# Start-up path reworked: first weight chunk re-laid and loaded in quarters, x loaded from the scalar queue, and matmul and schedule order adjusted in the attention parts

A Trainium2 kernel in raw Bass, reviewed for correctness before it was run.

## The reference

~~~python
import math
import jax, jax.numpy as jnp
from jax import lax
import numpy as np
D_MODEL = 1024
BATCH = 1
SEQ = 256
DEPTH = 4
MEM_LEN = 256
N_MIXERS = 3
MIX_W = 3 * D_MODEL // 4
XATTN_HEADS = 4
XATTN_W = D_MODEL - MIX_W
XATTN_HD = XATTN_W // XATTN_HEADS
DA_HD = 64
DA_HEADS = MIX_W // (2 * DA_HD)
Q_BLOCK = 128
N_BUCKETS = 32
MAX_DISTANCE = 128
HG_DK = 128
HG_HEADS = MIX_W // HG_DK
HG_DV = MIX_W // HG_HEADS
HG_CHUNK = 64
CONV_W = 3
D_FF = ((8 * D_MODEL // 3 + 255) // 256) * 256
LN_EPS = 1e-5
ALPHA = (2 * DEPTH) ** 0.25
BETA = (8 * DEPTH) ** -0.25
N_ATTN = (DEPTH + 2) // 3
N_HGRN = (DEPTH + 1) // 3
N_CONV = DEPTH // 3
ATTN_IN = 3 * MIX_W + XATTN_W
HGRN_IN = 5 * MIX_W + XATTN_W
CONV_IN = 3 * MIX_W + XATTN_W
kernel_name = 'hybrid_diffattn_hgrn2_shortconv_encoder'
def _layer_norm(x, g, b):
    xf = x.astype(jnp.float32)
    xc = xf - jnp.mean(xf, -1, keepdims=True)
    var = jnp.mean(xc * xc, -1, keepdims=True)
    y = xc * lax.rsqrt(var + LN_EPS) * g.astype(jnp.float32) + b.astype(jnp.float32)
    return y.astype(x.dtype)
def _rms_norm(x, g):
    xf = x.astype(jnp.float32)
    y = xf * lax.rsqrt(jnp.mean(xf * xf, -1, keepdims=True) + LN_EPS)
    return (y * g.astype(jnp.float32)).astype(x.dtype)
def _dwconv3(x, w):
    xp = jnp.pad(x, ((0, 0), (1, 1), (0, 0)))
    return xp[:, :-2] * w[0] + xp[:, 1:-1] * w[1] + xp[:, 2:] * w[2]
def _t5_bucket(rel):
    half = N_BUCKETS // 2
    max_exact = half // 2
    ret = jnp.where(rel > 0, half, 0)
    n = jnp.abs(rel)
    nf = jnp.maximum(n, 1).astype(jnp.float32)
    large = max_exact + (jnp.log(nf / max_exact) / math.log(MAX_DISTANCE / max_exact)
                         * (half - max_exact)).astype(jnp.int32)
    large = jnp.minimum(large, half - 1)
    return ret + jnp.where(n < max_exact, n, large)
def _diff_attention(p, lam_params, subln, rel_bias, layer):
    b, s, _ = p.shape
    q, k, v = jnp.split(p, 3, axis=-1)
    q = q.reshape(b, s, DA_HEADS, 2, DA_HD) * (DA_HD ** -0.5)
    k = k.reshape(b, s, DA_HEADS, 2, DA_HD)
    v = v.reshape(b, s, DA_HEADS, 2 * DA_HD)
    lam_init = 0.8 - 0.6 * math.exp(-0.3 * layer)
    lp = lam_params.astype(jnp.float32)
    lam = jnp.exp(jnp.sum(lp[0] * lp[1])) - jnp.exp(jnp.sum(lp[2] * lp[3])) + lam_init
    n_blk = s // Q_BLOCK
    q_blocks = q.reshape(b, n_blk, Q_BLOCK, DA_HEADS, 2, DA_HD).transpose(1, 0, 2, 3, 4, 5)
    k_pos = jnp.arange(s, dtype=jnp.int32)
    table = rel_bias.astype(jnp.float32)
    def block(args):
        qb, blk = args
        q_pos = blk * Q_BLOCK + jnp.arange(Q_BLOCK, dtype=jnp.int32)
        bias = table[_t5_bucket(k_pos[None, :] - q_pos[:, None])].transpose(2, 0, 1)
        logits = jnp.einsum('bqhmd,bkhmd->bmhqk', qb, k).astype(jnp.float32) + bias
        probs = jax.nn.softmax(logits, axis=-1)
        w = (probs[:, 0] - lam * probs[:, 1]).astype(v.dtype)
        return jnp.einsum('bhqk,bkhe->bqhe', w, v)
    o = lax.map(block, (q_blocks, jnp.arange(n_blk, dtype=jnp.int32)))
    o = o.transpose(1, 0, 2, 3, 4).reshape(b, s, DA_HEADS, 2 * DA_HD)
    o = _rms_norm(o, subln) * (1.0 - lam_init)
    return o.reshape(b, s, MIX_W)
def _hgrn2(p, lower_bounds, norm_w, layer):
    b, s, _ = p.shape
    f32 = jnp.float32
    q, i, g, f_fw, f_bw = jnp.split(p, 5, axis=-1)
    lbw = jax.nn.softmax(lower_bounds.astype(f32), axis=0)
    lb = (jnp.cumsum(lbw, axis=0) - lbw[0])[layer][:, None, None, :]
    z = jnp.stack([f_fw, jnp.flip(f_bw, 1)]).astype(f32)
    log_f = jnp.logaddexp(jnp.log(lb), jnp.log1p(-lb) + jax.nn.log_sigmoid(z))
    k = -jnp.expm1(log_f)
    qd = jax.nn.silu(jnp.stack([q, jnp.flip(q, 1)]).astype(f32)) * (HG_DK ** -0.5)
    vd = jnp.stack([i, jnp.flip(i, 1)]).astype(f32)
    def to_chunks(t, d):
        return t.reshape(2 * b, s // HG_CHUNK, HG_CHUNK, HG_HEADS, d).transpose(1, 0, 3, 2, 4)
    mask = jnp.tril(jnp.ones((HG_CHUNK, HG_CHUNK), dtype=bool))
    def step(state, xs):
        qc, kc, vc, gc = xs
        cum = jnp.cumsum(gc, axis=2)
        rel = jnp.where(mask[:, :, None], cum[:, :, :, None, :] - cum[:, :, None, :, :], -jnp.inf)
        attn = jnp.einsum('nhtk,nhtsk,nhsk->nhts', qc, jnp.exp(rel), kc)
        o = attn @ vc + jnp.einsum('nhtk,nhkv->nhtv', qc * jnp.exp(cum), state)
        last = cum[:, :, -1:, :]
        state = (jnp.exp(last[:, :, 0, :])[..., None] * state
                 + jnp.einsum('nhsk,nhsv->nhkv', kc * jnp.exp(last - cum), vc))
        return state, o
    state0 = jnp.zeros((2 * b, HG_HEADS, HG_DK, HG_DV), f32)
    _, o = lax.scan(step, state0, (to_chunks(qd, HG_DK), to_chunks(k, HG_DK),
                                   to_chunks(vd, HG_DV), to_chunks(log_f, HG_DK)))
    o = o.transpose(1, 0, 3, 2, 4).reshape(2, b, s, HG_HEADS, HG_DV)
    o = o[0] + jnp.flip(o[1], 1)
    o = _rms_norm(o, norm_w.reshape(HG_HEADS, HG_DV)).reshape(b, s, MIX_W)
    return (o * jax.nn.silu(g.astype(f32))).astype(p.dtype)
def _short_conv(p, conv_w):
    gb, gc, h = jnp.split(p, 3, axis=-1)
    return gb * _dwconv3(gc * h, conv_w)
def _memory_attention(q, mem, w_kv):
    b, s, _ = q.shape
    m = mem.shape[1]
    km, vm = jnp.split(mem @ w_kv, 2, axis=-1)
    q = q.reshape(b, s, XATTN_HEADS, XATTN_HD) * (XATTN_HD ** -0.5)
    km = km.reshape(b, m, XATTN_HEADS, XATTN_HD)
    vm = vm.reshape(b, m, XATTN_HEADS, XATTN_HD)
    logits = jnp.einsum('bshd,bmhd->bhsm', q, km).astype(jnp.float32)
    probs = jax.nn.softmax(logits, axis=-1).astype(vm.dtype)
    return jnp.einsum('bhsm,bmhd->bshd', probs, vm).reshape(b, s, XATTN_W)
def _conv_ffn(x, w_up, w_conv, w_down):
    h = _dwconv3(x @ w_up, w_conv)
    a, v = jnp.split(h, 2, axis=-1)
    return (jax.nn.silu(a) * v) @ w_down
def setup_inputs(seed: int = 0) -> dict:
    key = jax.random.key(seed)
    ks = jax.random.split(key, 18)
    def nrm(k, shape, scale):
        return jax.random.normal(k, shape, jnp.float32) * scale
    return {
        'x': nrm(ks[0], (BATCH, SEQ, D_MODEL), 1.0),
        'mem': nrm(ks[1], (BATCH, MEM_LEN, D_MODEL), 1.0),
        'rel_bias': nrm(ks[2], (N_BUCKETS, DA_HEADS), 0.5),
        'attn_w_in': nrm(ks[3], (N_ATTN, D_MODEL, ATTN_IN), D_MODEL ** -0.5),
        'attn_lambda': nrm(ks[4], (N_ATTN, 4, DA_HD), 0.1),
        'attn_subln': 1.0 + nrm(ks[5], (N_ATTN, 2 * DA_HD), 0.02),
        'hgrn_w_in': nrm(ks[6], (N_HGRN, D_MODEL, HGRN_IN), D_MODEL ** -0.5),
        'hgrn_lower_bound': 1.0 + nrm(ks[7], (DEPTH, 2, MIX_W), 0.1),
        'hgrn_norm': 1.0 + nrm(ks[8], (N_HGRN, MIX_W), 0.02),
        'conv_w_in': nrm(ks[9], (N_CONV, D_MODEL, CONV_IN), D_MODEL ** -0.5),
        'conv_w': nrm(ks[10], (N_CONV, CONV_W, MIX_W), CONV_W ** -0.5),
        'mem_w_kv': nrm(ks[11], (DEPTH, D_MODEL, 2 * XATTN_W), D_MODEL ** -0.5),
        'w_o': nrm(ks[12], (DEPTH, D_MODEL, D_MODEL), BETA * D_MODEL ** -0.5),
        'ln_gain': 1.0 + nrm(ks[13], (DEPTH, 2, D_MODEL), 0.02),
        'ln_bias': nrm(ks[14], (DEPTH, 2, D_MODEL), 0.02),
        'ffn_w_up': nrm(ks[15], (DEPTH, D_MODEL, 2 * D_FF), D_MODEL ** -0.5),
        'ffn_conv': nrm(ks[16], (DEPTH, CONV_W, 2 * D_FF), CONV_W ** -0.5),
        'ffn_w_down': nrm(ks[17], (DEPTH, D_FF, D_MODEL), BETA * D_FF ** -0.5),
    }
def reference(x, mem, rel_bias, attn_w_in, attn_lambda, attn_subln, hgrn_w_in,
              hgrn_lower_bound, hgrn_norm, conv_w_in, conv_w, mem_w_kv, w_o,
              ln_gain, ln_bias, ffn_w_up, ffn_conv, ffn_w_down):
    for layer in range(DEPTH):
        kind, j = layer % N_MIXERS, layer // N_MIXERS
        if kind == 0:
            p = x @ attn_w_in[j]
            mixed = _diff_attention(p[..., :3 * MIX_W], attn_lambda[j], attn_subln[j], rel_bias, layer)
        elif kind == 1:
            p = x @ hgrn_w_in[j]
            mixed = _hgrn2(p[..., :5 * MIX_W], hgrn_lower_bound, hgrn_norm[j], layer)
        else:
            p = x @ conv_w_in[j]
            mixed = _short_conv(p[..., :3 * MIX_W], conv_w[j])
        recalled = _memory_attention(p[..., 3 * MIX_W if kind != 1 else 5 * MIX_W:], mem, mem_w_kv[layer])
        y = jnp.concatenate([mixed, recalled], axis=-1) @ w_o[layer]
        x = _layer_norm(ALPHA * x + y, ln_gain[layer, 0], ln_bias[layer, 0])
        f = _conv_ffn(x, ffn_w_up[layer], ffn_conv[layer], ffn_w_down[layer])
        x = _layer_norm(ALPHA * x + f, ln_gain[layer, 1], ln_bias[layer, 1])
    return x
_drawn_inputs = setup_inputs
def setup_inputs(seed=0):
    import zlib
    import numpy as np
    out = dict(_drawn_inputs(seed))
    spreads = {}
    factors = {'attn_subln': 8.0, 'hgrn_lower_bound': 8.0, 'hgrn_norm': 25.421}
    for name, (base, spread) in spreads.items():
        noise = np.random.default_rng([zlib.crc32(name.encode()), seed]).standard_normal(out[name].shape)
        drawn = base * np.exp(spread * noise) if base else spread * noise
        out[name] = __import__('jax').numpy.asarray(drawn.astype(out[name].dtype))
    for name, factor in factors.items():
        out[name] = (out[name] * factor).astype(out[name].dtype)
    return out
~~~

## The kernel before

This version passed the check below.

Parts that the change does not touch are left out, as marked.

~~~python
import math
from contextlib import ExitStack
import numpy as np
import concourse.bass as bass
from concourse import mybir
P = 128
SEQ = 256
D = 1024
KT = D // P
TT = SEQ // P
DEPTH = 4
MIX = 768
HEADS = MIX // P
PAIRS = HEADS // 2
XH = 4
XHD = 64
XW = XH * XHD
HD = 64
NB = 32
MAXD = 128
DFF = 2816
GROUPS = DFF // (2 * P)
UPT = 2 * DFF // P
EPS = 1e-5
ALPHA = (2 * DEPTH) ** 0.25
UNIT = 8 * P
WARM_UP = 2
WARM_NORM = 6
RAW, SPLIT, AHEAD = 5, 5, 4
LEVELS = 8
ALU = mybir.AluOpType
ACT = mybir.ActivationFunctionType
# ... lines 33 to 35 left out
AX = mybir.AxisListType.X
def layer_kind(layer):
    return ("attn", "hgrn", "conv")[layer % 3]
def make_schedule():
# ... lines 40 to 47 left out
    LATER = {"UA": "taps", "UB": "taps"}
    def chunk(form, role, layer, index, between=(), after=(), held=False):
        c = len(chunks)
        chunks.append((form, role, layer, index))
# ... lines 52 to 58 left out
        late.clear()
        if role in LATER:
            late.append((LATER[role], c))
        if not held and c:
            split_units(2 * c + 1 + AHEAD)
        items.append(("half", c, 1))
        if levels:
            round_early(2 * c + 2 + AHEAD)
        items.extend(after)
    items.extend([("cut", "x", 0), ("cut", "x", 1), ("begin", 0), ("cut", "x", 2), ("cut", "x", 3), ("begin", 1)])
    for u in range(1, AHEAD):
        split_units(u)
    norms = 0
    for layer in range(DEPTH):
        kind = layer_kind(layer)
        it = lambda name, *a: (name, layer, *a)
        chunk("F", "XQ", layer, 0)
        if layer == 0:
            split_units(1 + AHEAD)
        if kind == "attn":
            order = [("F", "QK", h) for h in range(HEADS)] + [("T", "V", 0), ("T2", "V", 1), ("T2", "V", 2)]
            at = {0: [it("xlog", 0), it("xlog", 1)], 1: [it("xexp", 0)], 2: [it("xexp", 1), it("xprob", 0)],
# ... lines 81 to 87 left out
                  19: [it("pv", 4), it("pv", 5), it("ms", 1), it("tok", 1), it("ms", 2)], 20: [it("scale", 1), it("tok", 2)],
                  21: [it("scale", 2)]}
            at[14].append(("seed", 2 * layer, 0))
            at[16].append(("seed", 2 * layer, 1))
            if layer == 0:
                order[2:2] = [("F", "KM", 0), ("T", "VM", 0)]
                rows, at = at, {h + 4: row for h, row in at.items() if h > 3}
                for h in range(4):
                    at[6 + h] = rows[h] + at.get(6 + h, [])
                at[1], at[2] = [("bias_rows",)], [("cut", "mem", q) for q in range(4)]
                at[5] = [("prepare",)]
        elif kind == "conv":
            order = [("F", "CG", 0), ("F", "CG", 1), ("F", "CB", 0), ("F", "CG", 2), ("F", "CG", 3), ("F", "CB", 1),
                     ("F", "CG", 4), ("F", "CG", 5), ("F", "CB", 2)]
            at = {0: [it("xlog", 0), it("xexp", 0), it("xlog", 1), it("xexp", 1)], 1: [it("xprob", 0), it("xprob", 1)],
                  4: [it("xturn", 0)], 5: [it("xpv", 0)], 8: [it("xturn", 1)], 9: [it("xpv", 1)]}
            at.update({15: [("seed", 2 * layer, 1)], 16: [("seed", 2 * layer, 0)]})
        else:
            order = []
            for p in range(PAIRS):
                order += [("F", "FF", p), ("F", "FB", p), ("F", "HQ", p)]
# ... lines 109 to 175 left out
def trunk_kernel(nc, stream, x, x_t, mem_t, rel_bias, ln, lam, subln, lower, hnorm, cconv, fconv,
# ... lines 177 to 214 left out
    EARLY_TURNS = {(m, 1) for m in range(2 * DEPTH - 1)}
# ... lines 216 to 260 left out
    with ExitStack() as ctx:
        def sb(name, shape, dt=F32):
            return ctx.enter_context(nc.sbuf_tensor(name, shape, dt))
        def sem(name):
            return ctx.enter_context(nc.semaphore(name))
        PAIR = [ctx.enter_context(nc.psum_tensor(f"pair{b}", [P, 2, 512], F32)) for b in range(2)]
        PROJ, SIDE = [t[:, 0, :] for t in PAIR], [t[:, 1, :] for t in PAIR]
        ACC_PAIR = [ctx.enter_context(nc.psum_tensor(f"acc{b}", [P, 2, 512], F32)) for b in range(2)]
        ACC = [t[:, i, :] for t in ACC_PAIR for i in range(2)]
# ... lines 270 to 286 left out
        with ExitStack() as place:
            def here(name, shape, dt=F32):
                return place.enter_context(nc.sbuf_tensor(name, shape, dt))
            prob = here("prob", [P, 2, 2, 2, SEQ])
            xprobT = here("xprobT", [P, 2, 2, SEQ])
        with ExitStack() as place:
            gate = here("gate", [P, PAIRS, 512])
            OD = here("od", [P, PAIRS, 2, 2, P])
# ... lines 295 to 321 left out
        QD, KE, TOT = [[t[:, d] for d in range(2)] for t in (qd, ke, tot)]
        q0 = sb("q0", [P, HEADS, SEQ])
        ksum = sb("ksum", [P, HEADS, SEQ])
        DG = sb("dg", [P, PAIRS, 2, 2, P])
# ... lines 326 to 366 left out
        def head_out(layer, p):
            return QD[0][:, 2 * p:2 * p + 2, :].rearrange("p h s -> p (h s)") if layer == 1 else a_out[:, p, :]
        def head_sq(layer, p):
            return QD[1][:, 2 * p:2 * p + 2, :].rearrange("p h s -> p (h s)") if layer == 1 else a_sq[:, p, :]
        raw_landed = [sem(f"raw_landed{i}") for i in range(RAW)]
        hi_ready, lo_ready, unit_done = sem("hi_ready"), sem("lo_ready"), sem("unit_done")
        first_hi, first_lo = sem("first_hi"), sem("first_lo")
        acc_done, seeded = sem("acc_done"), sem("seeded")
        x_landed = sem("x_landed")
        xT_landed = [sem("xT_landed0"), sem("xT_landed1")]
        first_landed = sem("first_landed")
        cut_hi, cut_lo = [{"x": sem(f"x_{name}"), "mem": sem(f"mem_{name}")} for name in ("hi", "lo")]
        mem_landed, ident_landed = sem("mem_landed"), sem("ident_landed")
        table_landed, small_landed, bias_landed, rows_out = sem("table_landed"), sem("small_landed"), sem("bias_landed"), sem("rows_out")
        gains_landed, out_landed = sem("gains_landed"), sem("out_landed")
        consts_ready = sem("consts_ready")
        turned, turn_hi, turn_lo = sem("turned"), sem("turn_hi"), sem("turn_lo")
        rows_done, rows_ready = sem("rows_done"), sem("rows_ready")
        xq_lower, qk_lower = sem("xq_lower"), sem("qk_lower")
        xq_ready, km_ready, vm_ready = sem("xq_ready"), sem("km_ready"), sem("vm_ready")
# ... lines 387 to 404 left out
        scratch = nc.dram_tensor("bias_scratch", [HEADS, 512], F32, kind="Internal").ap()
# ... lines 406 to 411 left out
        SMALL = 16 * (len(small) - 2 + 1)
# ... lines 413 to 471 left out
            return of[:, q // 2, at:at + 512].rearrange("p (k s) -> p k s", k=2)
        def turn_parts(item):
            return range(2) if len(item) == 3 else item[3:]
        block = ctx.enter_context(nc.Block())
        @block.sync
        def _(sp):
            def load_unit(u):
                sp.dma_start(raw[:, u % RAW, :], stream[u // 2, :, (u % 2) * UNIT:(u % 2 + 1) * UNIT]).then_inc(
                    raw_landed[u % RAW], 16)
            def load_xT(h):
                sp.dma_start(x_tok[:, h], xT_dram[:, h]).then_inc(xT_landed[h], 16)
            load_xT(0)
            sp.dma_start(raw[:, 0, 0:512], stream[0, :, 0:512]).then_inc(first_landed, 16)
            load_xT(1)
            sp.dma_start(raw[:, 0, 512:UNIT], stream[0, :, 512:UNIT]).then_inc(raw_landed[0], 16)
            for u in range(1, RAW):
                load_unit(u)
            for dst, src in small[:2]:
                sp.dma_start(dst[:], src).then_inc(table_landed, 16)
            def load_small(n):
                if n < len(small):
                    dst, src = small[n]
                    sp.dma_start(dst[:], src).then_inc(small_landed, 16)
                elif n == len(small):
                    sp.dma_start(lam_w[:], bass.AP(tensor=lam.tensor, offset=0, ap=[[0, P], [1, 2 * 4 * HD]])).then_inc(
                        small_landed, 16)
            def load_bias():
                sp.dma_start(bias[:], bass.AP(tensor=scratch.tensor, offset=1,
                                              ap=[[1, P], [512, HEADS], [1, 384]])).then_inc(bias_landed, 16)
            for u in range(RAW, 2 * nchunks):
                c = u // 2
                sp.wait_ge(lo_ready, u - RAW + 1)
                load_unit(u)
                if u == RAW:
                    sp.dma_start(y_tok[:], memT_dram).then_inc(mem_landed, 16)
                if u == RAW + 2:
                    sp.dma_start(ident[:], ident_c).then_inc(ident_landed, 16)
                if u >= RAW + 3:
                    load_small(2 + u - RAW - 3)
                if u == RAW + 16:
                    sp.wait_ge(cut_lo["x"], 4)
                    sp.dma_start(x_tok[:], x_dram).then_inc(x_landed, 16)
                if u % 2 == 0 and c in load_gains:
                    m = load_gains[c]
                    if m >= 1:
                        sp.wait_ge(x_ready, x_count(m - 1, 1, 1))
                    sp.dma_start(gains[:], bass.AP(tensor=ln.tensor, offset=m * 2 * D,
                                                   ap=[[0, P], [1, 2 * D]])).then_inc(gains_landed, 16)
                if u == RAW + 6:
                    sp.wait_ge(rows_ready, 1)
                    sp.dma_start(scratch, bias_rows[:]).then_inc(rows_out, 16)
                if u == RAW + 8:
                    sp.wait_ge(rows_out, 16)
                    load_bias()
                if u == 2 * first_of(2, ("CG",)) + 16:
                    sp.wait_ge(x_ready, x_count(3, 1, 1))
                    load_bias()
            for t in range(TT):
                for h in range(2):
                    at = slice(h * 512, (h + 1) * 512)
                    sp.wait_ge(x_ready, x_count(2 * DEPTH - 1, t, h))
                    sp.dma_start(out_dram[:, t, at], x_tok[:, t, at]).then_inc(out_landed, 16)
            sp.wait_ge(out_landed, 16 * 2 * TT)
        @block.tensor
        def _(pe):
# ... lines 537 to 543 left out
                if n >= 2:
                    pe.wait_ge(*logits_read(n - 2))
                return ACC[2 * (n % 2)], ACC[2 * (n % 2) + 1]
            def half(c, i, pos, begun=False):
                form, role, layer, index = chunks[c]
                a_hi, a_lo = act_of(*chunks[c])
                chunks_of_sum = 4 if role == "WO" else GROUPS
                final = form == "O" and index[0] == chunks_of_sum - 1
                held = form == "O" and index[0] == chunks_of_sum - 2
                if c == 0:
                    pe.wait_ge(*(hi_ready, 2) if i else (first_hi, 1))
                else:
                    pe.wait_ge(lo_ready, 2 * c + (2 if final or c in early else i + 1))
                slot = (2 * c + i) % SPLIT
                if i == 0:
                    if role in ("KM", "VM"):
                        pe.wait_ge(cut_lo["mem"], 4)
                    elif role == "WO":
                        if index[0] == 0:
                            pe.wait_ge(xmix_ready, 2 * layer + 2)
                            pe.wait_ge(seeded, 4 * (2 * layer + 1))
# ... lines 565 to 570 left out
                    else:
                        n = norms_before(layer, role)
                        xT_turned = 4 * n
                        if c and n == 0:
                            pe.wait_ge(cut_lo["x"], 4)
                        if n and not begun and c not in early:
                            pe.wait_ge(turn_lo, xT_turned - 1 if form == "F" else xT_turned)
# ... lines 578 to 599 left out
                elif role in ("UA", "UB") or c in conv_wide | xq_wide | qk_wide:
# ... lines 601 to 609 left out
                    for k in range(0, KT, 2):
                        if i == 0 and k == KT // 2 and xT_turned:
                            pe.wait_ge(turn_lo, xT_turned)
                        for kk in range(k, k + 2):
                            pe.matmul(bank, w_hi[:, slot, kk * P:(kk + 1) * P], xT[:, kk].rearrange("p a s -> p (a s)"),
                                      start=(kk == 0), stop=(kk == KT - 1), skip_group_check=True)
                        for kk in range(k, k + 2):
                            last = pe.matmul(bank[:, 0:SEQ], w_lo[:, slot, kk * P:(kk + 1) * P], xT[:, kk, 0, :],
                                             start=False, stop=(kk == KT - 1), skip_group_check=True)
                elif c == 0:
                    bank, every = PROJ[0][:, i * SEQ:(i + 1) * SEQ], slice(0, SEQ)
                    for k4 in (0, KT // 2):
                        if i == 0 and k4:
                            pe.wait_ge(hi_ready, 1)
                        for a, part in ((a_hi, cut_hi), (a_lo, cut_lo)):
                            for k in range(k4, k4 + KT // 2):
                                if i == 0 and k % 2 == 0:
                                    pe.wait_ge(part["x"], k // 2 + 1)
                                pe.matmul(bank, w_hi[:, slot, k * P:(k + 1) * P], a(k, every), start=(a is a_hi and k == 0), stop=False)
                        if k4 == 0:
                            pe.wait_ge(*(lo_ready, 2) if i else (first_lo, 1))
                        elif i == 0:
                            pe.wait_ge(lo_ready, 1)
                        for k in range(k4, k4 + KT // 2):
                            at = slice(k * P, (k + 1) * P)
                            last = pe.matmul(bank, w_lo[:, slot, at], a_hi(k, every), start=False, stop=(k == KT - 1))
                elif form == "F":
                    bank = PROJ[proj_ord[c] % 2][:, i * SEQ:(i + 1) * SEQ]
                    every = slice(0, SEQ)
                    first, end = (0, KT // 2) if begun else (KT // 2 if i == 1 and c in parted else 0, KT)
                    for k in range(first, end):
                        at = slice(k * P, (k + 1) * P)
                        if i == 0 and k == KT // 2 and role != "KM" and xT_turned:
                            pe.wait_ge(turn_lo, xT_turned)
                        pe.matmul(bank, w_hi[:, slot, at], a_hi(k, every), start=(k == 0), stop=False)
# ... lines 645 to 708 left out
            for pos, item in enumerate(items):
# ... lines 710 to 725 left out
                elif name == "turn":
                    what, t = item[1:3]
                    for b in turn_parts(item):
                        if item[1:3] not in EARLY_TURNS:
                            side(pos, b)
                        bank = turn_bank(pos, b)
                        pe.wait_ge(x_ready, x_count(what, t, b))
                        for k in range(4):
                            last = pe.matmul(bank[:, k * P:(k + 1) * P], x_tok[:, t, (4 * b + k) * P:(4 * b + k + 1) * P],
                                             ident[:], start=(k == 0), stop=True, is_transpose=True, skip_group_check=True)
                        last.then_inc(turned, 1)
                elif name == "bias_rows":
                    bank = side(pos, 0)
                    pe.wait_ge(table_landed, 32)
                    pe.matmul(bank[0:HEADS, :], table[:], onehot[:], start=True, stop=True).then_inc(rows_done, 1)
                elif name == "xlog":
                    layer, pr = item[1:]
                    pe.wait_ge(xq_ready, layer + 1)
                    pe.wait_ge(km_ready, layer + 1)
                    banks = logits_banks(pos)
                    for i in range(2):
                        for t in range(TT):
                            last = pe.matmul(banks[i][:, t * SEQ:(t + 1) * SEQ],
                                             xq[64 * i:64 * i + 64, pr, t * P:(t + 1) * P],
                                             km[64 * i:64 * i + 64, pr, :], start=t == 0, stop=True, skip_group_check=True)
                    last.then_inc(logits_done, 1)
                elif name == "log":
                    layer, h = item[1:]
                    u = ordinal[pos]
                    pe.wait_ge(qk_ready, u + 1)
                    banks = logits_banks(pos)
                    for i in range(2):
                        for t in range(TT):
                            last = pe.matmul(banks[i][:, t * SEQ:(t + 1) * SEQ],
                                             qk[64 * i:64 * i + 64, u % 2, 0, t * P:(t + 1) * P],
                                             qk[64 * i:64 * i + 64, u % 2, 1, :], start=t == 0, stop=True, skip_group_check=True)
                    last.then_inc(logits_done, 1)
                elif name == "xturn":
                    n = prob_ord[pos]
                    if ordinal[pos] == 0:
                        pe.wait_ge(ident_landed, 16)
                    pe.wait_ge(xprob_ready, ordinal[pos] + 1)
# ... lines 768 to 780 left out
                            last = pe.transpose(bank[:, k * SEQ + t * P:k * SEQ + (t + 1) * P],
                                                prob[:, n % 2, 0, t, k * P:(k + 1) * P], ident[:])
                    last.then_inc(prob_turned, 1)
                elif name == "xpv":
                    layer, pr = item[1:]
                    u = ordinal[pos]
                    pe.wait_ge(xprobT_ready, 2 * u + 2)
                    pe.wait_ge(vm_ready, layer + 1)
                    bank = side(pos)
                    for i in range(2):
                        for k in range(2):
                            last = pe.matmul(bank[64 * i:64 * i + 64, 0:SEQ],
                                             vm[:, k, (2 * pr + i) * XHD:(2 * pr + i + 1) * XHD],
                                             xprobT[:, i, k, :], start=(k == 0), stop=(k == 1))
                    last.then_inc(xpv_done, 1)
                elif name == "pv":
                    layer, h = item[1:]
                    u = ordinal[pos]
                    pe.wait_ge(probT_ready, u + 1)
                    pe.wait_ge(v_ready, values_of(layer, h // 2))
# ... lines 801 to 855 left out
        def _(act):
            def round_unit(u):
                act.wait_ge(raw_landed[u % RAW], 16 * (u // RAW + 1))
                if u >= SPLIT:
                    act.wait_ge(unit_done, u - SPLIT + 1)
                nc.scalar.activation(w_hi[:, u % SPLIT, :], raw[:, u % RAW, :], ACT.Copy).then_inc(hi_ready, 1)
            def post(c):
                form, role, layer, index = chunks[c]
# ... lines 864 to 867 left out
                if form == "T2":
                    if index == 2:
                        at = slice(256, MIX)
                        act.wait_ge(value_done, sum(ch[0] == "T2" for ch in chunks[:c + 1]) // 2)
                        nc.scalar.activation(v_tok[:, 0, at], PROJ[(n - 1) % 2][:], ACT.Copy).then_inc(v_ready, 1)
                        act.wait_ge(unit_done, 2 * c + 2)
                        nc.scalar.activation(v_tok[:, 1, at], bank[:], ACT.Copy).then_inc(v_ready, 1)
                    return
                if role != "CB" or c in conv_wide:
                    act.wait_ge(unit_done, 2 * c + 2)
                if c in xq_wide:
                    nc.scalar.activation(xq[:], PAIR[n % 2][:, :, SEQ:512], ACT.Copy, scale=XHD ** -0.5).then_inc(xq_lower, 1)
                elif role == "XQ":
                    nc.scalar.activation(xq[:], bank[:].rearrange("p (a s) -> p a s", a=2), ACT.Copy,
                                         scale=XHD ** -0.5).then_inc(xq_ready, 1)
                elif role == "KM":
                    nc.scalar.activation(km[:], bank[:].rearrange("p (a s) -> p a s", a=2), ACT.Copy).then_inc(km_ready, 1)
                elif role == "VM":
                    nc.scalar.activation(vm[:], bank[:].rearrange("p (a s) -> p a s", a=2), ACT.Copy).then_inc(vm_ready, 1)
                elif role == "QK":
                    if u >= 2:
                        act.wait_ge(logits_done, head_logit[u - 2] + 1)
                    if c in qk_wide:
                        low = PAIR[n % 2][:, :, SEQ:512]
                        nc.scalar.activation(qk[:, u % 2, 0, :], low[:, 0, :], ACT.Copy, scale=HD ** -0.5)
                        nc.scalar.activation(qk[:, u % 2, 1, :], low[:, 1, :], ACT.Copy).then_inc(qk_lower, 1)
                    else:
                        nc.scalar.activation(qk[:, u % 2, 0, :], bank[:, 0:SEQ], ACT.Copy, scale=HD ** -0.5)
                        nc.scalar.activation(qk[:, u % 2, 1, :], bank[:, SEQ:512], ACT.Copy).then_inc(qk_ready, 1)
                elif role in ("V", "HV"):
                    nc.scalar.activation(v_tok[:, :, index * 256:(index + 1) * 256],
                                         bank[:].rearrange("p (a s) -> p a s", a=2), ACT.Copy).then_inc(v_ready, 1)
                elif role in ("UA", "UB"):
                    w = 0 if role == "UA" else 1
                    m = GROUPS * layer + index
                    if m >= 1:
                        act.wait_ge(conv_ready, 2 * (m - 1) + w + 1)
                    nc.scalar.activation(hid[:, w], PAIR[n % 2][:, :, SEQ:512], ACT.Copy).then_inc(lower_out, 1)
                elif role in ("FF", "FB"):
                    m = sig_ord[c]
# ... lines 908 to 916 left out
                elif role == "CG":
                    if u >= 1:
                        act.wait_ge(prod_ready, u)
                    if c in conv_wide:
                        nc.scalar.activation(hid[:, 0], ACC_PAIR[n % 2][:, :, SEQ:512], ACT.Copy).then_inc(h_ready, 1)
                    else:
                        nc.scalar.activation(hid[:, 0, 0, :], bank[:, SEQ:512], ACT.Copy).then_inc(h_ready, 1)
                elif role == "CB" and c in conv_wide:
                    if u >= 1:
                        act.wait_ge(gb_read, u)
                    nc.scalar.activation(sil[:], ACC_PAIR[n % 2][:, :, SEQ:512], ACT.Copy).then_inc(h_ready, 1)
            def gates(c):
                form, role, layer, index = chunks[c]
# ... lines 930 to 952 left out
                for i in range(2):
                    last = nc.scalar.activation(cv[:, w, i, :], hid[:, w, i, :], ACT.Copy,
                                                scale=fconv_w[:, layer, 1, first + i:first + i + 1])
                last.then_inc(cv_ready, 1)
                if role == "UB":
                    act.wait_ge(conv_ready, 2 * m + 1)
                    if m >= 1:
                        act.wait_ge(g_ready, m)
                    nc.scalar.activation(sil[:], cv[:, 0], ACT.Silu).then_inc(silu_ready, 1)
            for pos, item in enumerate(items):
                name = item[0]
                if name == "cut":
                    what, q = item[1:]
                    if q % 2 == 0 and (what == "x" or q == 0):
                        act.wait_ge(xT_landed[q // 2] if what == "x" else mem_landed, 16)
                    src, hi = (x_tok, xT_hi) if what == "x" else (y_tok, memT_hi)
                    nc.scalar.activation(hi[:, 2 * q:2 * q + 2, :], quarter(src, q), ACT.Copy).then_inc(cut_hi[what], 1)
                elif name == "begin":
                    at = slice(item[1] * 512, item[1] * 512 + 512)
                    act.wait_ge(raw_landed[0] if item[1] else first_landed, 16)
                    nc.scalar.activation(w_hi[:, 0, at], raw[:, 0, at], ACT.Copy).then_inc(hi_ready if item[1] else first_hi, 1)
                elif name == "taps":
                    middle_taps(item[1])
                elif name == "gates":
                    gates(item[1])
                elif name == "hi":
                    round_unit(item[1])
                elif name == "half" and item[2] == 1:
                    post(item[1])
                elif name == "prepare":
# ... lines 983 to 986 left out
                elif name == "turn":
                    what, t = item[1:3]
                    n = turn_ord[what, t]
                    for b in turn_parts(item):
                        act.wait_ge(turned, 2 * n + b + 1)
                        nc.scalar.activation(xT_hi[:, 4 * b:4 * b + 4, t * P:(t + 1) * P],
                                             turn_bank(pos, b)[:].rearrange("p (k s) -> p k s", k=4),
                                             ACT.Copy).then_inc(turn_hi, 1)
                elif name == "seed":
                    m, t = item[1], item[2]
# ... lines 997 to 1009 left out
                elif name == "bias_rows":
                    act.wait_ge(rows_done, 1)
                    nc.scalar.activation(bias_rows[:], side_bank(pos)[0:HEADS, :], ACT.Copy).then_inc(
                        rows_ready, 1)
                elif name in ("xexp", "exp"):
# ... lines 1015 to 1027 left out
                elif name == "xturn":
                    u = ordinal[pos]
                    for i in range(2):
# ... lines 1031 to 1033 left out
                        nc.scalar.activation(xprobT[:, i], side_bank(pos, i)[:].rearrange(
                            "p (k s) -> p k s", k=2), ACT.Copy).then_inc(xprobT_ready, 1)
                elif name == "turnw":
                    h, u = item[2], ordinal[pos]
                    act.wait_ge(prob_turned, u + 1)
                    nc.scalar.activation(probT[:, h], side_bank(pos)[:].rearrange(
                        "p (k s) -> p k s", k=2), ACT.Copy).then_inc(probT_ready, 1)
                elif (name == "pv" and item[2] % 2) or name == "hpv":
                    p = item[2] // 2 if name == "pv" else item[2]
# ... lines 1043 to 1050 left out
                elif name == "scale" and layer_kind(item[1]) == "attn":
                    layer, p = item[1:]
                    act.wait_ge(scale_done, ordinal[pos] + 1)
                    nc.scalar.activation(mixT_hi[:, 2 * p:2 * p + 2, :], side_bank(pos)[:].rearrange("p (a s) -> p a s", a=2),
                                         ACT.Copy, scale=sub_gain[:, min(layer, 1):min(layer, 1) + 1]).then_inc(scale_hi, 1)
                elif name == "keys":
                    p, n = item[2], item[3]
                    b = 2 ** (n - 1)
                    act.wait_ge(fw_ready[p], max(3, 3 * n - 2))
                    nc.scalar.activation(level_keys(p).rearrange("p (n two b) -> p n two b", two=2, b=b),
                                         crossed(ke, 0, 2 * p * SEQ, 512, b), ACT.Copy).then_inc(keys_ready[p], 1)
                elif name == "level" and item[3] == LEVELS:
                    p = item[2]
                    act.wait_ge(level_done[p], LEVELS + 1)
                    nc.scalar.activation(OD[:, p], side_bank(pos)[:].rearrange(
                        "p (i k s) -> p i k s", i=2, k=2), ACT.Copy).then_inc(off_ready, 1)
        @block.vector
        def _(dve):
# ... lines 1069 to 1074 left out
            def lo_unit(u):
                dve.wait_ge(hi_ready, u + 1)
                if u >= SPLIT:
                    dve.wait_ge(unit_done, u - SPLIT + 1)
                v.tensor_tensor(w_lo[:, u % SPLIT, :], raw[:, u % RAW, :], w_hi[:, u % SPLIT, :].bitcast(F32),
                                ALU.subtract).then_inc(lo_ready, 1)
            def split(hi, lo, src, done):
                link(v.tensor_copy(hi, src))
                v.tensor_tensor(lo, src, hi.bitcast(F32), ALU.subtract).then_inc(done, 1)
            def taps(dst, src, weights):
                for i in range(len(dst)):
                    last = v.scalar_tensor_tensor(dst[i][:, 1:SEQ], src[i][:, 0:SEQ - 1], weights(0, i),
# ... lines 1087 to 1141 left out
            def outgate(c):
                dve.wait_ge(sig_ready, sig_ord[c] + 1)
                v.tensor_tensor(gate[:, chunks[c][3], :], PROJ[proj_ord[c] % 2][:], sig[:, 0, :], ALU.mult).then_inc(sig_used, 1)
            def key_sums(layer, p):
                mine = slice(2 * p, 2 * p + 2)
# ... lines 1147 to 1211 left out
            for pos, item in enumerate(items):
                name = item[0]
                if name == "cut":
                    what, q = item[1:]
                    src, hi, lo = (x_tok, xT_hi, xT_lo) if what == "x" else (y_tok, memT_hi, memT_lo)
                    at = slice(2 * q, 2 * q + 2)
                    dve.wait_ge(cut_hi[what], q + 1)
                    v.tensor_tensor(lo[:, at, :], quarter(src, q), hi[:, at, :].bitcast(F32), ALU.subtract).then_inc(cut_lo[what], 1)
                elif name == "begin":
                    at = slice(item[1] * 512, item[1] * 512 + 512)
                    dve.wait_ge(hi_ready if item[1] else first_hi, 1)
                    v.tensor_tensor(w_lo[:, 0, at], raw[:, 0, at], w_hi[:, 0, at].bitcast(F32), ALU.subtract).then_inc(
                        lo_ready if item[1] else first_lo, 1)
                elif name == "lo":
                    lo_unit(item[1])
                elif name == "half" and item[2] == 1:
                    post(item[1])
                elif name == "taps":
                    outer_taps(item[1])
                elif name == "q0":
                    first_queries(item[1])
                elif name == "sums":
# ... lines 1234 to 1240 left out
                elif name == "turn":
                    what, t = item[1:3]
                    n = turn_ord[what, t]
                    for b in turn_parts(item):
                        at = (slice(None), slice(4 * b, 4 * b + 4), slice(t * P, (t + 1) * P))
                        dve.wait_ge(turn_hi, 2 * n + b + 1)
                        v.tensor_tensor(xT_lo[at], turn_bank(pos, b)[:].rearrange("p (k s) -> p k s", k=4),
                                        xT_hi[at].bitcast(F32), ALU.subtract).then_inc(turn_lo, 1)
                elif name == "stats":
                    m, t = item[1], item[2]
# ... lines 1251 to 1257 left out
                    link(v.bn_aggr(mean_var[:, t, :], stats[:, t].rearrange("p a b -> p (a b)")))
                    v.tensor_scalar(var_eps[:, t:t + 1], mean_var[:, t, 1:2], EPS, None, ALU.add).then_inc(var_ready, 1)
                elif name == "norm":
                    m, t = item[1], item[2]
# ... lines 1262 to 1270 left out
                    centre(0)
                    dve.wait_ge(rstd_ready, TT * m + t + 1)
                    scale(0)
                    centre(1)
                    scale(1)
                elif name in ("xlog", "log"):
# ... lines 1277 to 1291 left out
                    link(last)
                    v.tensor_scalar(neg_max[:, s, :], row_max[:, s, :], -1.0, None, ALU.mult).then_inc(max_ready, 1)
                elif name in ("xprob", "prob"):
                    n = prob_ord[pos]
# ... lines 1296 to 1336 left out
                elif name == "scale":
# ... lines 1338 to 1340 left out
                    if layer_kind(layer) == "attn":
# ... lines 1342 to 1344 left out
                        v.scalar_tensor_tensor(mixT_lo[:, at, :], two(bank[:]), gain, mixT_hi[:, at, :].bitcast(F32),
                                               ALU.mult, ALU.subtract).then_inc(mix_ready, 1)
                    else:
                        dve.wait_ge(mix_ready, PAIRS * layer + p)
# ... lines 1349 to 1357 left out
                elif name == "level":
# ... lines 1359 to 1362 left out
                    if n < LEVELS:
                        dst, src = DG[:, p].rearrange("p i k s -> p (i k s)"), side_bank(pos)[:]
                        if n == 0:
                            v.tensor_copy(dst, src).then_inc(level_read[p], 1)
                        else:
                            dve.wait_ge(level_read[p], n)
                            mask = masks[:, n:n + 1, :].broadcast_to([P, 4, P])
                            v.copy_predicated(dst.rearrange("p (j s) -> p j s", j=4), mask,
                                              src.rearrange("p (j s) -> p j s", j=4)).then_inc(level_read[p], 1)
        @block.gpsimd
        def _(pool):
# ... lines 1374 to 1378 left out
            for pos, item in enumerate(items):
                name = item[0]
                if name == "stats":
                    m, t = item[1], item[2]
                    pool.wait_ge(var_ready, TT * m + t + 1)
                    if m == 0 and t == 0:
                        pool.wait_ge(consts_ready, 3)
# ... lines 1386 to 1391 left out
def stream_layout(inputs):
# ... lines 1393 to 1397 left out
    for c, (form, role, layer, index) in enumerate(chunks):
# ... lines 1399 to 1408 left out
               "FB": 4 * MIX + 256 * index, "CB": 256 * index, "UA": 256 * index, "UB": DFF + 256 * index}.get(role)
        if form == "T2":
            rows = slice((index - 1) * 512, index * 512)
            stream[c] = w[rows, col:col + 512].reshape(4, P, 512).transpose(1, 0, 2).reshape(P, 2 * UNIT)
            continue
        if form == "T":
            stream[c] = w[:, col:col + 256].reshape(KT, P, 256).transpose(1, 0, 2).reshape(P, 2 * UNIT)
            continue
        cols = {"QK": (P * index, MIX + P * index), "CG": (MIX + P * index, 2 * MIX + P * index)}.get(role)
        for i, tile in tiles(w, cols or (col, col + P)):
            stream[c, :, i * KT * P:(i + 1) * KT * P] = tile
    return stream
def features_first(tokens):
    return tokens.reshape(SEQ, KT, P).transpose(2, 1, 0).reshape(P, KT * SEQ)
def shape_constants():
    half, exact = NB // 2, NB // 4
    rel = np.arange(-SEQ + 1, SEQ + 1)
    n = np.abs(rel)
    nf = np.maximum(n, 1).astype(np.float32)
# ... lines 1428 to 1439 left out
def kernel(**inputs):
# ... lines 1441 to 1458 left out
    args = {k[3:]: nc.dram_tensor(k, v.shape, mybir.dt.from_np(v.dtype), kind="ExternalInput").ap()
            for k, v in arrays.items()}
    out = nc.dram_tensor("out_0", (1, SEQ, D), F32, kind="ExternalOutput").ap()
# ... lines 1462 to 1465 left out
~~~

## The change

The change shortens the time before the first matmuls. Chunk 0 is laid out so that each quarter of its stream holds both output tiles for two contraction blocks, and x arrives in matching quarters on the scalar engine's queue, so the tensor engine can follow the loads quarter by quarter. The second chunk starts on the high parts of its weights before the low parts exist. The logits and memory-value matmuls are interleaved so that neighbours use different row or column tiles, and two layer-0 items move to places where their engines have more room.

~~~diff
--- before.py
+++ after.py
@@ -64,10 +64,11 @@
         items.append(("half", c, 1))
         if levels:
             round_early(2 * c + 2 + AHEAD)
         items.extend(after)
-    items.extend([("cut", "x", 0), ("cut", "x", 1), ("begin", 0), ("cut", "x", 2), ("cut", "x", 3), ("begin", 1)])
-    for u in range(1, AHEAD):
+    for q in range(4):
+        items.extend([("cut", "x", q), ("begin", q)])
+    for u in range(2, AHEAD):
         split_units(u)
     norms = 0
     for layer in range(DEPTH):
         kind = layer_kind(layer)
@@ -93,10 +94,12 @@
                 order[2:2] = [("F", "KM", 0), ("T", "VM", 0)]
                 rows, at = at, {h + 4: row for h, row in at.items() if h > 3}
                 for h in range(4):
                     at[6 + h] = rows[h] + at.get(6 + h, [])
-                at[1], at[2] = [("bias_rows",)], [("cut", "mem", q) for q in range(4)]
+                at[0], at[2] = [("bias_rows",)], [("cut", "mem", q) for q in range(4)]
                 at[5] = [("prepare",)]
+                at[9].remove(it("xprob", 1))
+                at[10].append(it("xprob", 1))
         elif kind == "conv":
             order = [("F", "CG", 0), ("F", "CG", 1), ("F", "CB", 0), ("F", "CG", 2), ("F", "CG", 3), ("F", "CB", 1),
                      ("F", "CG", 4), ("F", "CG", 5), ("F", "CB", 2)]
             at = {0: [it("xlog", 0), it("xexp", 0), it("xlog", 1), it("xexp", 1)], 1: [it("xprob", 0), it("xprob", 1)],
@@ -372,10 +375,10 @@
         hi_ready, lo_ready, unit_done = sem("hi_ready"), sem("lo_ready"), sem("unit_done")
         first_hi, first_lo = sem("first_hi"), sem("first_lo")
         acc_done, seeded = sem("acc_done"), sem("seeded")
         x_landed = sem("x_landed")
-        xT_landed = [sem("xT_landed0"), sem("xT_landed1")]
-        first_landed = sem("first_landed")
+        xT_landed = [sem(f"xT_landed{q}") for q in range(4)]
+        first_landed = [sem("first_landed0"), sem("first_landed2")]
         cut_hi, cut_lo = [{"x": sem(f"x_{name}"), "mem": sem(f"mem_{name}")} for name in ("hi", "lo")]
         mem_landed, ident_landed = sem("mem_landed"), sem("ident_landed")
         table_landed, small_landed, bias_landed, rows_out = sem("table_landed"), sem("small_landed"), sem("bias_landed"), sem("rows_out")
         gains_landed, out_landed = sem("gains_landed"), sem("out_landed")
@@ -477,18 +480,17 @@
         def _(sp):
             def load_unit(u):
                 sp.dma_start(raw[:, u % RAW, :], stream[u // 2, :, (u % 2) * UNIT:(u % 2 + 1) * UNIT]).then_inc(
                     raw_landed[u % RAW], 16)
-            def load_xT(h):
-                sp.dma_start(x_tok[:, h], xT_dram[:, h]).then_inc(xT_landed[h], 16)
-            load_xT(0)
-            sp.dma_start(raw[:, 0, 0:512], stream[0, :, 0:512]).then_inc(first_landed, 16)
-            load_xT(1)
-            sp.dma_start(raw[:, 0, 512:UNIT], stream[0, :, 512:UNIT]).then_inc(raw_landed[0], 16)
-            for u in range(1, RAW):
+            for q in range(4):
+                at = slice(q % 2 * 512, q % 2 * 512 + 512)
+                sp.dma_start(raw[:, q // 2, at], stream[0, :, q * 512:(q + 1) * 512]).then_inc(
+                    raw_landed[q // 2] if q % 2 else first_landed[q // 2], 16)
+            for u in range(2, RAW):
+                if u == RAW - 1:
+                    for dst, src in small[:2]:
+                        sp.dma_start(dst[:], src).then_inc(table_landed, 16)
                 load_unit(u)
-            for dst, src in small[:2]:
-                sp.dma_start(dst[:], src).then_inc(table_landed, 16)
             def load_small(n):
                 if n < len(small):
                     dst, src = small[n]
                     sp.dma_start(dst[:], src).then_inc(small_landed, 16)
@@ -549,11 +551,11 @@
                 a_hi, a_lo = act_of(*chunks[c])
                 chunks_of_sum = 4 if role == "WO" else GROUPS
                 final = form == "O" and index[0] == chunks_of_sum - 1
                 held = form == "O" and index[0] == chunks_of_sum - 2
-                if c == 0:
-                    pe.wait_ge(*(hi_ready, 2) if i else (first_hi, 1))
-                else:
+                if (c, i) == (1, 0):
+                    pe.wait_ge(hi_ready, 3)
+                elif c:
                     pe.wait_ge(lo_ready, 2 * c + (2 if final or c in early else i + 1))
                 slot = (2 * c + i) % SPLIT
                 if i == 0:
                     if role in ("KM", "VM"):
@@ -616,24 +618,29 @@
                         for kk in range(k, k + 2):
                             last = pe.matmul(bank[:, 0:SEQ], w_lo[:, slot, kk * P:(kk + 1) * P], xT[:, kk, 0, :],
                                              start=False, stop=(kk == KT - 1), skip_group_check=True)
                 elif c == 0:
-                    bank, every = PROJ[0][:, i * SEQ:(i + 1) * SEQ], slice(0, SEQ)
-                    for k4 in (0, KT // 2):
-                        if i == 0 and k4:
-                            pe.wait_ge(hi_ready, 1)
-                        for a, part in ((a_hi, cut_hi), (a_lo, cut_lo)):
-                            for k in range(k4, k4 + KT // 2):
-                                if i == 0 and k % 2 == 0:
-                                    pe.wait_ge(part["x"], k // 2 + 1)
-                                pe.matmul(bank, w_hi[:, slot, k * P:(k + 1) * P], a(k, every), start=(a is a_hi and k == 0), stop=False)
-                        if k4 == 0:
-                            pe.wait_ge(*(lo_ready, 2) if i else (first_lo, 1))
-                        elif i == 0:
-                            pe.wait_ge(lo_ready, 1)
-                        for k in range(k4, k4 + KT // 2):
-                            at = slice(k * P, (k + 1) * P)
-                            last = pe.matmul(bank, w_lo[:, slot, at], a_hi(k, every), start=False, stop=(k == KT - 1))
+                    banks, every = [PROJ[0][:, j * SEQ:(j + 1) * SEQ] for j in range(2)], slice(0, SEQ)
+                    for q in (2 * i, 2 * i + 1):
+                        pe.wait_ge(*(hi_ready, i + 1) if q % 2 else (first_hi, i + 1))
+                        for w, a, part in ((w_hi, a_hi, cut_hi), (w_hi, a_lo, cut_lo), (w_lo, a_hi, None)):
+                            if part:
+                                pe.wait_ge(part["x"], q + 1)
+                            else:
+                                pe.wait_ge(*(lo_ready, i + 1) if q % 2 else (first_lo, i + 1))
+                            for k in (2 * q, 2 * q + 1):
+                                for j in range(2):
+                                    at = (k % 4 * 2 + j) * P
+                                    last = pe.matmul(banks[j], w[:, slot, at:at + P], a(k, every), start=(part is cut_hi and k + j == 0),
+                                                     stop=(w is w_lo and k == KT - 1), skip_group_check=True)
+                elif (c, i) == (1, 0):
+                    bank, every = PROJ[1][:, 0:SEQ], slice(0, SEQ)
+                    for k in range(KT):
+                        pe.matmul(bank, w_hi[:, slot, k * P:(k + 1) * P], a_hi(k, every), start=(k == 0), stop=False)
+                        pe.matmul(bank, w_hi[:, slot, k * P:(k + 1) * P], a_lo(k, every), start=False, stop=False)
+                    pe.wait_ge(lo_ready, 3)
+                    for k in range(KT):
+                        last = pe.matmul(bank, w_lo[:, slot, k * P:(k + 1) * P], a_hi(k, every), start=False, stop=(k == KT - 1))
                 elif form == "F":
                     bank = PROJ[proj_ord[c] % 2][:, i * SEQ:(i + 1) * SEQ]
                     every = slice(0, SEQ)
                     first, end = (0, KT // 2) if begun else (KT // 2 if i == 1 and c in parted else 0, KT)
@@ -742,10 +749,10 @@
                     layer, pr = item[1:]
                     pe.wait_ge(xq_ready, layer + 1)
                     pe.wait_ge(km_ready, layer + 1)
                     banks = logits_banks(pos)
-                    for i in range(2):
-                        for t in range(TT):
+                    for t in range(TT):
+                        for i in range(2):
                             last = pe.matmul(banks[i][:, t * SEQ:(t + 1) * SEQ],
                                              xq[64 * i:64 * i + 64, pr, t * P:(t + 1) * P],
                                              km[64 * i:64 * i + 64, pr, :], start=t == 0, stop=True, skip_group_check=True)
                     last.then_inc(logits_done, 1)
@@ -753,10 +760,10 @@
                     layer, h = item[1:]
                     u = ordinal[pos]
                     pe.wait_ge(qk_ready, u + 1)
                     banks = logits_banks(pos)
-                    for i in range(2):
-                        for t in range(TT):
+                    for t in range(TT):
+                        for i in range(2):
                             last = pe.matmul(banks[i][:, t * SEQ:(t + 1) * SEQ],
                                              qk[64 * i:64 * i + 64, u % 2, 0, t * P:(t + 1) * P],
                                              qk[64 * i:64 * i + 64, u % 2, 1, :], start=t == 0, stop=True, skip_group_check=True)
                     last.then_inc(logits_done, 1)
@@ -786,10 +793,10 @@
                     u = ordinal[pos]
                     pe.wait_ge(xprobT_ready, 2 * u + 2)
                     pe.wait_ge(vm_ready, layer + 1)
                     bank = side(pos)
-                    for i in range(2):
-                        for k in range(2):
+                    for k in range(2):
+                        for i in range(2):
                             last = pe.matmul(bank[64 * i:64 * i + 64, 0:SEQ],
                                              vm[:, k, (2 * pr + i) * XHD:(2 * pr + i + 1) * XHD],
                                              xprobT[:, i, k, :], start=(k == 0), stop=(k == 1))
                     last.then_inc(xpv_done, 1)
@@ -958,20 +965,24 @@
                     act.wait_ge(conv_ready, 2 * m + 1)
                     if m >= 1:
                         act.wait_ge(g_ready, m)
                     nc.scalar.activation(sil[:], cv[:, 0], ACT.Silu).then_inc(silu_ready, 1)
+            for q in range(4):
+                at = slice(q % 2 * 512, q % 2 * 512 + 512)
+                nc.scalar.dma_start(x_tok[:, q // 2, at], xT_dram[:, q // 2, at]).then_inc(xT_landed[q], 16)
             for pos, item in enumerate(items):
                 name = item[0]
                 if name == "cut":
                     what, q = item[1:]
-                    if q % 2 == 0 and (what == "x" or q == 0):
-                        act.wait_ge(xT_landed[q // 2] if what == "x" else mem_landed, 16)
+                    if what == "x" or q == 0:
+                        act.wait_ge(xT_landed[q] if what == "x" else mem_landed, 16)
                     src, hi = (x_tok, xT_hi) if what == "x" else (y_tok, memT_hi)
                     nc.scalar.activation(hi[:, 2 * q:2 * q + 2, :], quarter(src, q), ACT.Copy).then_inc(cut_hi[what], 1)
                 elif name == "begin":
-                    at = slice(item[1] * 512, item[1] * 512 + 512)
-                    act.wait_ge(raw_landed[0] if item[1] else first_landed, 16)
-                    nc.scalar.activation(w_hi[:, 0, at], raw[:, 0, at], ACT.Copy).then_inc(hi_ready if item[1] else first_hi, 1)
+                    u, h = item[1] // 2, item[1] % 2
+                    at = slice(h * 512, h * 512 + 512)
+                    act.wait_ge(raw_landed[u] if h else first_landed[u], 16)
+                    nc.scalar.activation(w_hi[:, u, at], raw[:, u, at], ACT.Copy).then_inc(hi_ready if h else first_hi, 1)
                 elif name == "taps":
                     middle_taps(item[1])
                 elif name == "gates":
                     gates(item[1])
@@ -1217,12 +1228,13 @@
                     at = slice(2 * q, 2 * q + 2)
                     dve.wait_ge(cut_hi[what], q + 1)
                     v.tensor_tensor(lo[:, at, :], quarter(src, q), hi[:, at, :].bitcast(F32), ALU.subtract).then_inc(cut_lo[what], 1)
                 elif name == "begin":
-                    at = slice(item[1] * 512, item[1] * 512 + 512)
-                    dve.wait_ge(hi_ready if item[1] else first_hi, 1)
-                    v.tensor_tensor(w_lo[:, 0, at], raw[:, 0, at], w_hi[:, 0, at].bitcast(F32), ALU.subtract).then_inc(
-                        lo_ready if item[1] else first_lo, 1)
+                    u, h = item[1] // 2, item[1] % 2
+                    at = slice(h * 512, h * 512 + 512)
+                    dve.wait_ge(hi_ready if h else first_hi, u + 1)
+                    v.tensor_tensor(w_lo[:, u, at], raw[:, u, at], w_hi[:, u, at].bitcast(F32), ALU.subtract).then_inc(
+                        lo_ready if h else first_lo, 1)
                 elif name == "lo":
                     lo_unit(item[1])
                 elif name == "half" and item[2] == 1:
                     post(item[1])
@@ -1414,8 +1426,11 @@
         if form == "T":
             stream[c] = w[:, col:col + 256].reshape(KT, P, 256).transpose(1, 0, 2).reshape(P, 2 * UNIT)
             continue
         cols = {"QK": (P * index, MIX + P * index), "CG": (MIX + P * index, 2 * MIX + P * index)}.get(role)
+        if c == 0:
+            stream[c] = w[:, col:col + 256].reshape(KT, P, 256).transpose(1, 0, 2).reshape(P, 2 * UNIT)
+            continue
         for i, tile in tiles(w, cols or (col, col + P)):
             stream[c, :, i * KT * P:(i + 1) * KT * P] = tile
     return stream
 def features_first(tokens):
~~~

## The check

The check is the build for the chip, then a run in the instruction-level simulator with its race detector on. The run must end, and the outputs must be finite and agree with the reference within bounds. The ways it can end:

A. it passes
B. a data race: two accesses to the same memory (SBUF, PSUM or DRAM) that nothing orders, a PSUM bank conflict among them
C. a semaphore race: a wait that different increments can meet, or an increment or clear that is not ordered with a wait and can change what the wait sees
D. deadlock or hang: instructions wait on each other for ever, whether the build finds the cycle, the simulator stops, or the run times out
E. NaN or inf turns up in an output or on the way
F. wrong values: finite, but they differ from the reference by more than the check allows
G. a read of memory that was never written or still holds another tile's data, or an access out of bounds
H. the build refuses the kernel: no space, an operand or instruction that the hardware rules do not allow, or a check of the builder such as low-precision accumulation
I. the chip stops the program with an error

## The review, before the run

**Chunk 0 layout.** `stream_layout` now stores chunk 0 as `reshape(KT, P, 256)`, so unit 0 holds k=0..3 and unit 1 holds k=4..7, with 256 columns per k. PE reads `at = (k % 4 * 2 + j) * P` from slot i. For q=2 it reads k=4,5 at slot 1, columns 0..511, which is what `("begin", 2)` writes with u=1, h=0. Bank half j receives columns col+128j, as before, so the XQ evacuation still matches.

**hi/lo counts.**
- `first_hi` reaches 1 at q=0 and 2 at q=2. `hi_ready` reaches 1 at q=1 and 2 at q=3, and unit 2 brings it to 3. `first_lo` and `lo_ready` follow the same pattern on DVE.
- PE waits for `i + 1` on each, which matches.
- `split_units` now starts at 2, so "unit u gives `hi_ready` u+1" still holds.
- Each of these semaphores has one incrementing engine, in order.

**raw reuse.** `load_unit(5)` waits for `lo_ready` 1 and `load_unit(6)` for 2. Those increments come from the second half of units 0 and 1, after the first half on the same DVE queue. The old kernel relied on the same order for unit 0. `raw_landed[1]` gets 16 from q=3, so unit 6 waiting for 32 is right. `first_landed` is one semaphore for q=0 and one for q=2.

**x quarters.** `x_tok[:, q // 2, at]` is flat 512q, the two feature blocks that `quarter(src, q)` reads. Each quarter has its own `xT_landed[q]`, and ACT waits on it. SP overwrites `x_tok` only after `cut_lo["x"]` 4, which follows all four landings and both readers.

**PSUM bits in chunk 0.** Only k=0, j=0 with `cut_hi` starts. That clears the whole bank, so the j=1 columns are overwritten on first touch and accumulate afterwards. The group check is skipped there.

**Chunk 1, half 0.** PE waits for `hi_ready` 3, then `lo_ready` 3 before any `w_lo` read. `cut_hi` and `cut_lo` 4 were already waited for in half (0,1). `PROJ[1]` is in its first use, and there is exactly one start. Half (1,1) keeps the old path and its `lo_ready` 4.

**Logits order.** With t outside, `banks[0]` and `banks[1]` are separate banks, each with its own start at t=0. Columns 256..511 have clear bits at t=1. Each bank is written by one row tile only, and the last matmul is still the final one.

**xpv order.** Two groups are now open at once in one bank, with no `skip_group_check`. The outputs are partitions 0..63 and 64..127. The Trainium skill's page "PSUM — Partial Sum Buffer" says a start clears the bank only on the quadrants that the matmul writes, and that groups in different quadrants are independent. So i=1's start leaves i=0's bits set and k=1 accumulates. A checker that tracked groups by bank alone would refuse this or give wrong sums.

**bias_rows.** It moves before half (1,1). `table_landed` 32 comes from two loads issued before unit 4 with no wait in front of them. ACT blocks on `rows_done`, which needs only half (1,0) and those loads, so there is no cycle. `SIDE` and `PROJ` are separate banks.

**xprob move.** `at[9]` is a fresh list and `at[10]` is row 6 of this layer. The rows holding the remaining items are not shown. The move is likely safe if no `prob` item precedes the appended `xprob` and `xturn` 1 comes later. The probability slots alternate by `prob_ord[pos]`, so a swapped order could read the wrong slot, or stall PE on `xprob_ready` 2. The conv schedule leaves several halves between `xprob` and `xturn`, which suggests room.

**Numerics.** The same three products are summed in another order in fp32, which is harmless.

**Least trust.** The `xprob` move deserves the least, because its neighbours are out of sight. The interleaved `xpv` groups come second.

Chances: A 71%, B 4%, C 2%, D 7%, E 1%, F 7%, G 1%, H 6%, I 1%.

Forecast: A

## The result

The version passed the check. It also gave the right result on a Trainium2 chip.

## Which parts matter

Each of these was run through the same check:

- the change without its part at lines 376 to 490 (from `xT_landed = [sem("xT_landed0"), sem("xT_landed1")]`) of the kernel before: was refused by the build ("IndexError: list index out of range /   line 1478, in kernel: trunk_kernel(nc, **args, out=out) /   line 863, in trunk_kernel: @block.scalar")
- the change without its part at lines 553 to 747 (from `if c == 0:`) of the kernel before: passed the check

## Why

**What the run without the tensor-engine part shows.** The first left-out run was refused with an IndexError. This fits `xT_landed[q]` in the scalar block indexing a two-entry list, so the rest of the change stayed in place there.

The second run left out lines 553 to 747 and passed. By that range, the old chunk 0 matmuls then met the new chunk 0 stream. Old code reads block k of slot 0 as contraction block k of output tile 0. The new stream holds block k//2 of tile k%2 there. By reading, the layer-0 queries for the memory attention would then be wrong, yet the check passed.

A rough estimate from the reference suggests why. The recalled values have a spread of about 0.1, because they are softmax-weighted averages of 256 rows of about unit variance. The attention output is scaled to about 8 × 0.8 = 6.4 by `attn_subln`. Replacing the query-dependent part moves the first pre-norm sum by under one percent. The bounds are not printed. The pass therefore does not prove that the layout and the reader of chunk 0 agree. That rests on the code.

**Chunk 0 layout.** The stream uses `reshape(KT, P, 256)`, and PE reads `at = (k % 4 * 2 + j) * P` in slot i. For k=5, j=1 this is slot 1, column 384, the second tile of block 5.

**Start flag.** Both halves of `PROJ[0]` are open together, and `start=(part is cut_hi and k + j == 0)` fires once. The Trainium skill's page "PSUM — Partial Sum Buffer" says a start clears the written-bits of the whole bank in the quadrants it writes. A start at j=1 as well would have cleared tile 0's bits, and its k=1 product would have replaced the k=0 one (not run).

**Semaphore counts.** `begin` brings `first_hi` and `hi_ready` to 1 for unit 0 and to 2 for unit 1. PE waits for `i + 1`. `for u in range(2, AHEAD)` keeps unit 2 as `hi_ready` 3, which half (1,0) waits for. Starting at 1 would have rounded unit 1 twice and shifted every later count (not run).

**Landing and reuse.** Quarter 2 counts on `first_landed[1]` and quarter 3 on `raw_landed[1]`. Had both used `raw_landed[1]`, it would stand at 32 early, and unit 6's wait for 32 would pass before its load landed (not run). `load_unit(5)` and `load_unit(6)` wait for `lo_ready` 1 and 2, raised after the DVE has handled both halves of unit 0 and of unit 1. SP's overwrite of `x_tok` waits for `cut_lo["x"]` 4, behind all four landings.

**Interleaved xpv.** Groups at partitions 0 to 63 and 64 to 127 are open in one bank without `skip_group_check`. They share no quadrant, so neither start clears the other's bits. The full run accepted this.

**Logits order.** `banks[i]` keeps the two row tiles in separate banks. The `xlog` loop passed in both orders, since the second run restored the old one.

**Schedule moves.** `bias_rows` and `xprob` 1 were never run apart from the rest. Their neighbours are partly left out, so they rest on the runs that kept them and passed: the full version and, by its range, the second left-out run.

## On a chip

The run on a Trainium2 chip gave the right result, but one run does not cover every arrival order of the loads, which now come from two queues. The Trainium skill's page "DMA: Bandwidth & Descriptors" says such DMAs interleave on the same engines and are ordered only by their completion semaphores; by the code, each x quarter and each chunk 0 quarter is waited for by its own count.

## The review in hindsight

The forecast of A was right. It was carried by the counts for `first_hi`, `hi_ready` and `lo_ready`, by the separate landing semaphores, and by placing the two `xpv` groups in different quadrants, which the full run confirms.

Two weak points are real. The review says `bias_rows` "moves before half (1,1)" as settled, although the lines that place the rows of `at` are left out. It also gave no thought to how strongly the check would feel an error in the layer-0 memory queries. The second left-out run suggests that a mismatch between the chunk 0 stream and its reader stays inside the bounds, so the layout paragraph mattered for correctness but probably not for the letter. The `xprob` move, named as least trusted, gave no trouble in the full run.

## What to carry to other kernels

When a load is cut into pieces, recount every semaphore from its first increment, and check that a semaphore whose later waits assume a fixed amount per trip still gets exactly that amount. When accumulation groups are interleaved in one bank, check that groups sharing a quadrant either use disjoint columns and have a single start, on the first matmul issued there and covering all their quadrants, or (trn2 only) have no start on any matmul after a memset of the region to 0, and that any other start writes only quadrants that no open group uses. When a stored layout changes, match producer and reader index by index: here a run that appears to have paired the new layout with the old reader still passed the check.
